# A change to a kernel

A Trainium2 kernel in raw Bass. Each change is traced through the code before it is run; then its result is given, and at the end why.

## The inputs

From the reference program:

~~~python
D_MODEL = 2048
BATCH = 1
SEQ = 256
DEPTH = 1
CHUNK = 64
Q_BLOCK = 128
SSM_WIDTH = 1024
SSM_GROUP = 16
SSM_GROUPS = SSM_WIDTH // SSM_GROUP
SSM_STATE = 64
ATTN_WIDTH = 1024
N_HEADS = 8
HEAD_DIM = ATTN_WIDTH // N_HEADS // 2
V_DIM = 2 * HEAD_DIM
IN_WIDTH = SSM_WIDTH + 3 * ATTN_WIDTH + 2 * D_MODEL
_FF_RAW = -(-8 * D_MODEL // 3)
D_FF = -(-_FF_RAW // 256) * 256
N_BUCKETS = 32
MAX_DISTANCE = 128
RMS_EPS = 1e-6
SUBLN_EPS = 1e-5
DEPTH_2 = 2
CONV_DIM = 512
CONV_K = 3
MLA_HEADS = 8
QK_NOPE = 128
QK_ROPE = 64
QK_HEAD = QK_NOPE + QK_ROPE
V_DIM_2 = 128
MLA_DIM = MLA_HEADS * V_DIM_2
Q_LORA = 512
KV_LORA = 256
ROPE_THETA = 10000.0
RWKV_HEADS = 8
RWKV_N = 64
RWKV_DIM = RWKV_HEADS * RWKV_N
DECAY_LORA = 64
A_LORA = 64
RWKV_SHIFT_SIZES = (RWKV_DIM, DECAY_LORA, RWKV_DIM, RWKV_DIM, A_LORA)
RWKV_SHIFT_DIM = 3 * RWKV_DIM + DECAY_LORA + A_LORA
RWKV_GN_EPS = 64e-5
MIX_DIM = CONV_DIM + MLA_DIM + RWKV_DIM
IN_TOTAL = sum(IN_SIZES)
LN_EPS = 1e-5
def setup_inputs(seed=0):
    out = dict(first_inputs(seed))
    for name, value in second_inputs(seed + 1).items():
        if name != "x":
            out[name + "_2"] = value
    return out
def setup_inputs(seed=0):
    import zlib
    import numpy as np
    out = dict(_drawn_inputs(seed))
    spreads = {}
    factors = {'norm1_w': 2.839,
     'lam_re': 64.0,
     'lam_im': 33.704,
     'log_step': 23.081,
     'ssm_b_re': 45.528,
     'ssm_b_im': 45.331,
     'ssm_c_re': 47.096,
     'ssm_c_im': 47.136,
     'b_glu': 8.0,
     'q_norm_w': 5.386,
     'k_norm_w': 5.582,
     'lambda_k1': 2.677,
     'lambda_k2': 4.225,
     'subln_w': 5.797,
     'norm2_w': 3.679,
     'q_norm_g_2': 8.0,
     'kv_norm_g_2': 8.0,
     'rwkv_w0_2': 3.111,
     'rwkv_w2_2': 5.172,
     'rwkv_k_k_2': 64.0,
     'rwkv_k_a_2': 5.894,
     'rwkv_gn_g_2': 46.576,
     'rwkv_gn_b_2': 48.081}
    for name, (base, spread) in spreads.items():
        noise = np.random.default_rng([zlib.crc32(name.encode()), seed]).standard_normal(out[name].shape)
        drawn = base * np.exp(spread * noise) if base else spread * noise
        out[name] = __import__('jax').numpy.asarray(drawn.astype(out[name].dtype))
    for name, factor in factors.items():
        out[name] = (out[name] * factor).astype(out[name].dtype)
    return out
~~~

## The kernel

This version passes the check below. Parts that the changes do not touch are left out, as marked.

~~~python
from contextlib import ExitStack
import numpy as np
import concourse.bass as bass
from concourse import mybir
F32 = mybir.dt.float32
F32R = mybir.dt.float32r
I32 = mybir.dt.int32
ALU = mybir.AluOpType
ACT = mybir.ActivationFunctionType
AXX = mybir.AxisListType.X
MUL, ADD, SUB, MAX = ALU.mult, ALU.add, ALU.subtract, ALU.max
T = 256
# ... lines 13 to 18 left out
ARENA = 52900
# ... lines 20 to 53 left out
class Marks:
    def __init__(self, sem, *names):
        self.sem, self.per, self.made_so_far = sem, len(names), 0
        self.at = {n: i + 1 for i, n in enumerate(names)}
    def __call__(self, name, turn=0):
        return self.sem, self.per * turn + self.at[name]
    def made(self, name, turn=0):
        self.made_so_far += 1
        assert self.made_so_far == self.per * turn + self.at[name], (name, turn)
        return self.sem
class Job:
    def __init__(self, name, W, pieces, KT, home, tokens=False, first=0):
        self.name, self.W, self.pieces, self.KT = name, W, pieces, KT
        self.home, self.tokens, self.first = home, tokens, first
class Pace:
    def __init__(self, ends):
        self.ends, self.t, self.due, self.cap = ends, 0, 0.0, 0
    def go(self, n):
        a, self.t = self.t, max(self.t, min(self.t + n, self.cap))
        return range(a, self.t)
    def share(self, w):
# ... lines 75 to 77 left out
        return self.go(n)
    def until(self, name):
        return self.go(max(self.ends[name] - self.t, 0))
# ... lines 81 to 103 left out
def program(nc, A, out, ctx):
    def sem(name):
        return ctx.enter_context(nc.semaphore(name))
    def marks(name, *names):
        return Marks(sem(name), *names)
    arena = ctx.enter_context(nc.sbuf_tensor("arena", [128, ARENA], F32))
# ... lines 110 to 117 left out
    kept = nc.dram_tensor("kept", (2, 2, 128, 2048), F32, kind="Internal").ap()
    at = [0]
    def place(name, n, kind=F32):
        o = at[0]
        at[0] += -(-n // 8) * 8
        assert at[0] <= ARENA, (name, at[0])
# ... lines 124 to 127 left out
    def alloc(name, n):
        return place(name, n)[:, :]
# ... lines 130 to 146 left out
    M = {k: cst[:, 128 * i:128 * i + 128] for i, k in enumerate(MATS[:4])}
    M.update({k: cst[:, NFIRST + 128 * i:NFIRST + 128 * i + 128] for i, k in enumerate(MATS[4:])})
    iota, reset = cst[:, 512:512 + T], cst[:, 512 + T:512 + 3 * T]
    K = {k: cst[:, 512 + 3 * T + i:512 + 3 * T + i + 1] for i, k in enumerate(COLS)}
# ... lines 151 to 156 left out
    xt = v3(alloc("xt", 4096), 2)
# ... lines 158 to 168 left out
    at[0] = (ARENA - 384) // 8 * 8
# ... lines 170 to 172 left out
    def param(key, pieces):
# ... lines 174 to 177 left out
        for m, c, vec in pieces:
            rows_.append((prow[nrow // 128][nrow % 128:nrow % 128 + m, c:c + vec.shape[0] // m],
# ... lines 180 to 190 left out
    for l in range(2):
# ... lines 192 to 196 left out
        assert PC[f"muw{l}"] == PC[f"mu{l}"] + 12
    for k, n, vec in (("w0", 4, A["rwkv_w0_2"]), ("a0", 4, A["rwkv_a0_2"]), ("kk", 4, A["rwkv_k_k_2"]),
# ... lines 199 to 201 left out
                      ("kvg", 2, A["kv_norm_g_2"]), ("lng", 16, A["ln_g_2"]), ("lnb", 16, A["ln_b_2"])):
        param(f"{k}0", [(2 * n, 0, vec.rearrange("l a -> (l a)"))])
        PC[f"{k}1"] = PC[f"{k}0"] + n
    assert nrow <= 256
    at[0] = PHASE
# ... lines 207 to 224 left out
    at[0] = UNITS
    sets = [{k: alloc(f"u_{k}{i}", n) for k, n in (("fr", 512), ("co", 512), ("si", 512), ("zi", 1024), ("z", 1024), ("p", 1024))}
            for i in range(2)]
    turns = [(s["zi"], s["p"]) for s in sets] + [(xt[:, i, 0:1024], xt[:, i, 1024:2048]) for i in range(2)]
    at[0] = SCR
# ... lines 230 to 235 left out
    at[0] = QK
    YP = Pair("YP", 2048)
    at[0] = AFTER
# ... lines 239 to 242 left out
    at[0] = PHASE
    FF = Pair("FF", 44 * T)
    gt = [alloc(f"gt{i}", 512) for i in range(4)]
    at[0] = (ARENA - 1024) // 8 * 8
    ang, nn, cosT, sinT = alloc("ang", T), alloc("nn", T), alloc("cosT", T), alloc("sinT", T)
    at[0] = (ARENA - 1024) // 8 * 8
    csq = alloc("csq", 2 * T)
    at[0] = PHASE
    mixT = v3(flat(xt), 16)
# ... lines 252 to 254 left out
    rg, wa, kpe = v3(alloc("rg", 1024), 4), alloc("wa", T), alloc("kpe", T)
    ckv, cq = v3(alloc("ckv", 512), 2), v3(alloc("cq", 1024), 4)
    mg, cu = v3(alloc("mg", 2048), 8), v3(alloc("cu", 1024), 4)
    cy = mixT[:, 0:4, :]
    LOCAL = at[0]
    RB, wide = [], []
    for c in range(2):
        wide.append(alloc(f"r_AQ{c}", 1024))
        b = {"SA": alloc(f"r_SA{c}", 1024)}
        b["sg"], b["a"] = b["SA"][:, 0:512], b["SA"][:, 512:1024]
        b.update({k: alloc(f"r_{k}{c}", 512) for k in ("t0", "kk", "kp", "kb", "y", "bon")})
        b["cum"], b["t1"] = wide[c][:, 0:512], wide[c][:, 512:1024]
        b["AR"], b["PB"], b["PK"] = alloc(f"r_AR{c}", 1024), alloc(f"r_PB{c}", 1536), flat(mixT[:, 4 + 4 * c:8 + 4 * c, :])
        b["wc"], b["rn"], b["rv"] = alloc(f"r_wc{c}", 8), alloc(f"r_rn{c}", 8), alloc(f"r_rv{c}", 8)
        b["AQ"] = wide[c]
        b["bti"], b["kti"], b["bh"], b["kh"], b["Vt"], b["KH"] = b["a"], b["sg"], b["kb"], b["kk"], b["y"], b["kp"]
        b["LA"], b["LB"], b["P"] = b["t0"], b["kk"], b["kb"]
        b["XX"] = b["SA"].rearrange("p (q k s) -> p q k s", q=2, k=2)
        b["X"], b["XT"] = b["XX"][:, :, 0, :], b["XX"][:, :, 1, :]
        b["AU"] = [pair(rx, c), pair(kx, c)]
        b["FT"], b["ST"], b["yo"], b["v"] = b["t0"], b["kk"], b["kb"], b["a"]
        RB.append(b)
    at[0] = LAYER
    MXr, MXc = Pair("MXr", 1024), Pair("MXc", 1024)
    at[0] = LOCAL
    qn, kn = v3(alloc("qn", 2048), 8), v3(alloc("kn", 2048), 8)
    vM2 = v3(alloc("vM2", 2048), 2)
    qp = v3(alloc("qp", 1024), 4)
    rtmp, kp2 = alloc("rtmp", 512), alloc("kp2", T)
    ME = [(alloc(f"mP{i}", 384), alloc(f"mpT{i}", 384), alloc(f"mst{i}", 8)) for i in range(2)]
    OWN = like_the_parts()
    CQ, CK = Pair("CQ", 1024), Pair("CK", 512)
    at[0] = OWN
# ... lines 288 to 293 stand in the diff
    endc = place("endc", 16, F32R)[:, :].rearrange("p (s t k) -> p s t k", s=2, t=2)
    jobs = []
    def add(name, W, pieces, KT, home, **kw):
        jobs.append(Job(name, W, pieces, KT, home, **kw))
    def cols(name, n, W, c0, KT, home, **kw):
        for c in range(n):
            add(f"{name}{c}", W, [(c0 + 512 * c, 512)], KT, home, **kw)
    w1 = A["w_in"][0]
    cols("u", 2, w1, 0, 16, "VV")
    cols("q", 2, w1, 1024, 16, "AA", tokens=True)
    cols("k", 2, w1, 2048, 16, "AA", tokens=True)
    cols("v", 2, w1, 3072, 16, "AV", tokens=True)
    cols("gs", 4, w1, 4096, 16, "AA", tokens=True)
    cols("ga", 4, w1, 6144, 16, "AA", tokens=True)
    cols("glu", 2, A["w_glu"][0], 0, 8, "AA")
    cols("pa", 4, A["w_proj_attn"][0], 0, 8, "VV", tokens=True)
    cols("ps", 4, A["w_proj_ssm"][0], 0, 8, "VV", tokens=True)
    cols("wo", 4, A["w_out"][0], 0, 16, "VV", tokens=True)
    for c in range(11):
        add(f"fg{c}", A["w_ffn_gate"][0], [(512 * c, 512)], 16, "AA", tokens=True)
        add(f"fu{c}", A["w_ffn_up"][0], [(512 * c, 512)], 16, "VV", tokens=True)
    cols("fd", 4, A["w_ffn_down"][0], 0, 44, "VV", tokens=True)
    for l in range(2):
        W, Wq, Wk = A["w_in_2"][l], A["w_uq_2"][l], A["w_ukv_2"][l]
        add(f"misc{l}", W, [(4416, 64), (5504, 64), (2816, 64), (2816, 64), (2560, 256)], 16, "VA")
        for name, c, home in (("rk", 4480, "VV"), ("rv", 4992, "VV"), ("rr", 3904, "VV"), ("cq", 2048, "AV"),
                              ("rg", 5568, "AA"), ("cc", 512, "AV"), ("ch", 1024, "VV"), ("cg", 1536, "AA"),
                              ("mg0", 2880, "AA")):
            add(f"{name}{l}", W, [(c, 512)], 16, home)
        add(f"pq{l}", Wq, [(192 * i + 128, 64) for i in range(8)], 4, "AV")
        for c in range(2):
            add(f"nq{c}{l}", Wq, [(192 * (4 * c + i), 128) for i in range(4)], 4, "AV")
        for c in range(2):
            add(f"kn{c}{l}", Wk, [(256 * (4 * c + i), 128) for i in range(4)], 2, "AV")
        for c in range(2):
            add(f"vn{c}{l}", Wk, [(256 * (4 * c + i) + 128, 128) for i in range(4)], 2, "AV", tokens=True)
        for name, c, home in (("mg1", 3392, "AA"), ("cb", 0, "VV")):
            add(f"{name}{l}", W, [(c, 512)], 16, home)
        for c in range(4):
            add(f"xo{c}{l}", A["w_out_2"][l], [(512 * c, 512)], 16, "VV", first=12, tokens=True)
    STEP, PIECE, ENDS, OF, NA, NV, na, nv, filled = [], [], {}, {}, {}, {}, 0, 0, [0] * RAW
    for i, j in enumerate(jobs):
        j.banks = (0, 1) if i % 2 == 0 else (2, 3)
        for m in range(0, j.KT, 2):
            k, p = (j.first + m) % j.KT, len(PIECE)
            filled[p % RAW] += 16 * len(j.pieces)
            PIECE.append((j, k, filled[p % RAW], m + 2 == j.KT))
            STEP += [(j, k, p, 0, m == 0), (j, k + 1, p, 1, False)]
        OF[j.name], ENDS[j.name], j.over = j, len(STEP), len(PIECE)
        j.freed = []
        for h in j.home:
            na, nv = na + (h == "A"), nv + (h == "V")
            j.freed.append((h, na if h == "A" else nv))
        NA[j.name], NV[j.name] = na, nv
    NP = len(PIECE)
    s_raw = [sem(f"s_raw{i}") for i in range(RAW)]
    s_ones, s_cst, s_pos, s_n1, s_par = sem("s_ones"), sem("s_cst"), sem("s_pos"), sem("s_n1"), sem("s_par")
    s_x = [sem(f"s_x{c}") for c in range(4)]
# ... lines 352 to 357 stand in the diff
    s_evA, s_evV, s_fence = sem("s_evA"), sem("s_evV"), sem("s_fence")
    EV = {"A": s_evA, "V": s_evV}
    def freed(j, i):
        h, n = OF[j].freed[i]
        return EV[h], n
    def emptied(e, name):
        e.wait_ge(s_evA, NA[name])
        e.wait_ge(s_evV, NV[name])
    def over(name):
        return s_mm, OF[name].over
# ... lines 368 to 374 stand in the diff
    ENDING = [(3, 0), (3, 1)] + [(c, t) for c in range(3) for t in range(2)]
    RSA, RSV = marks("rstd_a", "s"), marks("rstd_v", "r")
    NST, NHI, NLV = marks("n_st", "s"), marks("n_hi", "h"), marks("n_lo", "l")
    PCP, PCV, ZERO = marks("pc_t", "c1", "c2"), marks("pc_v", "c1", "c2", "fix"), marks("zero", "z")
    SSP, SLT, SA = marks("ssm_p", "x"), marks("ssm_t", "lam"), marks("ssm_a", "dt", "mag", "fa", "cs")
    SV = marks("ssm_v", "li", "th", "tmp", "n1", "n2", "f1", "f2", "f3", "f4", "f5", "t2", "den", "rd", "nr", "u2",
               "fr0", "v2", "fi0", "fi", "re2", "re", "im2", "im", "bp")
    BPJ, CPJ, WTR = marks("bproj", "b"), marks("cproj", "c"), marks("wtr", "t")
    TA, WT, GEL = marks("turn_a", "p", "w", "co"), marks("wt", "w"), marks("gelu", "g")
    TU, ROT, YV = marks("turn_v", "st"), marks("rot", "z", "zi"), marks("ssm_y", "y")
    SCN = marks("scan", "s", "si", "co")
    DP, DA, DB, DN = marks("tbl", "t"), marks("dn_sq", "q"), marks("dn_t", "t"), marks("dn_v", "n")
    DQ, DR, DC = marks("dn_root", "s"), marks("dn_rec", "x", "c", "r"), marks("dn_c", "c")
    def qk_block(m):
        x = qT if m < 4 else kT
        return x[:, 512 * (m % 4):512 * (m % 4) + 512]
    DL, DLA = marks("lam_v", "l1", "l2", "l3", "lam", "hb"), marks("lam_a", "e")
    SC, EXP, TR, PT, OVP = marks("sc", "m0", "m1"), marks("exp", "e0", "e1"), marks("ptr", "t"), marks("pT", "p"), marks("pv", "o")
    DS = marks("soft", "mx0", "mx1", "rc0", "rc1", "lm", "e1", "p")
    OE, OSD, OQ, ONP, ONV = marks("o_a", "o"), marks("o_sd", "s"), marks("o_sq", "q"), marks("o_t", "n"), marks("o_v", "r", "o")
    HALF, HLF = ("xo30", "xo31"), marks("half", "h")
    YSA, YSV, ASA, ASV = marks("y_hi", "h"), marks("y_lo", "l"), marks("a_hi", "h"), marks("a_lo", "l")
    GV, GA, YSL = marks("glu_v", "g"), marks("glu_hi", "h"), marks("glu_lo", "l")
    GSP, MTN, MSA, MSV = marks("m_p", "a"), marks("m_turn", "t"), marks("m_hi", "h"), marks("m_lo", "l")
    FTN, FSA, FSV = marks("f_turn", "t"), marks("f_hi", "h"), marks("f_lo", "l")
    ROV, ROA = marks("ang_v", "c", "f", "n1", "n2", "c1", "c2", "c3", "s", "m"), marks("ang_a", "sin", "abs", "cos")
    MV, MA = marks("misc_v", "w1", "w2"), marks("misc_a", "t")
    SH, CH, CG = marks("shift", "a", "b", "c", "d"), marks("conv", "a", "b", "c"), marks("cgate", "g")
    BXA, BXV, RXA, RXV = marks("c_hi", "h"), marks("c_lo", "l"), marks("r_hi", "h"), marks("r_lo", "l")
    CQA, CQP = marks("c_sq", "q0", "q1", "k0"), marks("c_sum", "q", "k")
    RPE, RV_, RPO = marks("rope_t", "r"), marks("rope_v", "a", "d"), marks("rope_p", "c")
    MSC, MEX, MTR, MPT, MOV = marks("msc", "s"), marks("mexp", "e"), marks("mtr", "t"), marks("mpT", "p"), marks("mpv", "o")
    MX, MS = marks("msoft_x", "mx"), marks("msoft", "rc", "p")
# ... lines 408 to 432 left out
    def _(e):
        def quarter(c):
            w = slice(512 * c, 512 * c + 512)
            for t in range(2):
                e.dma_start(xt[:, t, w], A["x"][0, 128 * t:128 * t + 128, w]).then_inc(s_x[c], 16)
# ... lines 438 to 455 left out
        for i, name in enumerate(("lam_re", "lam_im")):
            e.dma_start(lam[i][0:32, :], A[name][0].rearrange("(n q) p -> n (q p)", q=2)).then_inc(s_s5, 16)
        e.dma_start(step, A["log_step"][0].partition_broadcast(128)).then_inc(s_s5, 16)
        bv = lambda n: A[n][0].rearrange("(n q) p c -> q p n c", q=2)
        cv = lambda n: A[n][0].rearrange("g c p -> (g c) p").rearrange("(i q) p -> q i p", q=128)
        for p in range(4, NP):
# ... lines 462 to 471 left out
            elif p == 17:
                e.dma_start(posi[:, :], A["positions_2"][0].partition_broadcast(128)).then_inc(s_pos, 16)
                e.dma_start(cst[:, NFIRST:NCONST], A["consts"][:, NFIRST:NCONST]).then_inc(s_cst, 16)
            for l, name in enumerate(("fd3", "xo30")):
# ... lines 476 to 480 left out
        for m, (c, t) in enumerate(ENDING):
            e.wait_ge(*OUT("o", m))
            e.dma_start(out[0, 128 * t:128 * t + 128, 512 * c:512 * c + 512], xr[:, t, 512 * c:512 * c + 512]).then_inc(s_out, 16)
        e.wait_ge(s_out, 16 * 8)
    @blk.tensor
    def _(e):
        at, taken = Pace(ENDS), {}
# ... lines 488 to 493 left out
        def operand(j, k):
            n, l = j.name[:-1], j.name[-1]
            if j.name == "u0" and k % 2 == 0:
                e.wait_ge(*NL("l", k // 2))
            elif j.name == "fg0" and k % 2 == 0:
                e.wait_ge(*NL("l", 8 + k // 2))
# ... lines 500 to 509 left out
            elif n == "misc" and k % 2 == 0:
                e.wait_ge(*NL("l", 16 + 8 * int(l) + k // 2))
# ... lines 512 to 522 left out
        def moving(j, k):
# ... lines 524 to 536 left out
            if n[:2] == "xo":
                return MXc.tile(k) if k < 4 else MXa.tile(k - 4) if k < 12 else MXr.tile(k - 12)
            return XX.tile(k)
        def step(t):
            j, k, p, i, first = STEP[t]
            end, w = t + 1 == ENDS[j.name], wp[p % PARTS]
            if first:
                for m, b in enumerate(j.banks):
# ... lines 545 to 560 left out
            elif j.tokens:
# ... lines 562 to 575 left out
        def main(steps):
            for t in steps:
                step(t)
# ... lines 579 to 581 left out
        def turned_x(stage, g):
            b, n = 4 + g % 4, 8 * stage + g
            bank(b, *(LY("y", g) if stage == 3 else NL("l", n)))
# ... lines 585 to 588 left out
            else:
                e.wait_ge(*LX("x", 2 * (g // 2) + 1))
            for k in range(2):
                for t in range(2):
                    src, o = (xr if stage == 3 else xt)[:, t, 256 * g + 128 * k:256 * g + 128 * k + 128], 256 * k + 128 * t
# ... lines 594 to 615 left out
        def entered(stage):
            for g in range(10):
# ... lines 618 to 623 left out
                if g > 1:
                    main(at.go(2))
# ... lines 626 to 652 left out
        def s_result(i):
            bank(6, *YV("y", i))
            e.wait_ge(*SCN("co", 2 * i + 1))
            for m, (w, x, part) in enumerate(((0, 0, 0), (1, 0, 1), (2, 1, 1), (1, 1, 0))):
# ... lines 657 to 661 left out
        for t in range(16):
# ... lines 663 to 668 left out
            for part in range(2):
                for k in range(2):
                    rows = slice(32 * (r + k), 32 * (r + k) + 32)
# ... lines 672 to 680 left out
        main(at.go(4))
# ... lines 682 to 691 left out
        def d_scores(c, u):
# ... lines 693 to 695 left out
            rows = (slice(0, 64), slice(64, 128))
            for m in range(2):
                bank(4 + m, *DS(f"mx{m}", k))
            for m, rw in enumerate(rows):
                mm(B[4 + m][:, 0:128], qh[rw, 0, h, :], kh[rw, 0, h, :], True, False)
            for m, rw in enumerate(rows):
# ... lines 702 to 732 left out
        main(at.go(10))
        main(at.until("ga3"))
        at.limit("wo3")
        for c in range(4):
            main(at.until(f"ps{c}"))
            main(at.go(6))
            turned_m(c)
        for c in range(4):
# ... lines 741 to 743 left out
            main(at.go(6))
            turned_x(1, 2 * c)
            turned_x(1, 2 * c + 1)
        for c in range(11):
            main(at.until(f"fu{c}"))
            main(at.go(6))
            turned_f(c)
        for c in range(4):
# ... lines 752 to 754 left out
            main(at.go(6))
            turned_x(2, 2 * c)
            turned_x(2, 2 * c + 1)
        def r_stage(l, c, i):
# ... lines 759 to 763 left out
            half = (slice(0, 64), slice(64, 128))
            def blocks(z, left, right):
                for m in range(8):
                    w = slice(64 * m, 64 * m + 64)
# ... lines 768 to 771 left out
            def crossing(o, L, R, to):
                for n in range(4):
                    for q in range(2):
                        w = slice(64 * n, 64 * n + 64)
# ... lines 776 to 868 left out
            elif 9 <= i < 19:
                lev = (i - 8) // 2
                bank(a, *V_(f"xt{lev}", l))
                bank(b, *V_(f"xt{lev}", l))
# ... lines 873 to 878 left out
                for q in range(2):
                    for n in range(4):
                        w, o = slice(64 * n, 64 * n + 64), 256 + 64 * n
                        for h in half:
                            last = mm(B[a + q][h, o:o + 64], v3(X["P"], 2)[h, q, w], X["XT"][h, q, w], n == 0, n == 3)
                last.then_inc(P_.made(f"xt{lev}", l), 1)
# ... lines 885 to 907 left out
            elif i == 21:
# ... lines 909 to 911 left out
                for n in range(4):
                    w = slice(64 * n, 64 * n + 64)
# ... lines 914 to 958 left out
        for l in range(2):
# ... lines 960 to 972 left out
            main(at.go(6))
# ... lines 974 to 984 left out
            for what, u in MLA_TURNS:
                for c in range(2):
                    h, k = MLA_HEADS[c][u], 8 * l + 2 * u + c
                    P, pT, _ = ME[c]
                    if what == "S" and c == 0:
                        two = [(B[4 + i], MLA_HEADS[i][u], slice(64 * (MLA_HEADS[i][u] % 2), 64 * (MLA_HEADS[i][u] % 2) + 64)) for i in range(2)]
                        e.wait_ge(*RV_("d", 3 * l + 2))
                        for i, (b, g, _) in enumerate(two):
# ... lines 993 to 997 left out
                        for i, (b, g, rw) in enumerate(two):
# ... lines 999 to 1020 left out
        emptied(e, "cb1")
# ... lines 1022 to 1026 left out
        for n, (c, t) in enumerate(ENDING[2:]):
            if n > 2:
                e.wait_ge(*OUT("o", n - 1))
            w = slice(512 * c, 512 * c + 512)
# ... lines 1031 to 1033 left out
    def _(e):
        at = Pace(ENDS)
        tt, ts, stt = e.tensor_tensor, e.tensor_scalar, e.scalar_tensor_tensor
# ... lines 1037 to 1044 left out
        def evac(j):
# ... lines 1046 to 1076 left out
            elif n in ("wo", "fd"):
                c = int(l)
                for i in range(2):
                    if j.name in HALF:
                        e.wait_ge(*(over(j.name) if i else HLF("h", HALF.index(j.name))))
                    x = xt[:, i, 512 * c:512 * c + 512]
# ... lines 1083 to 1138 left out
            elif n in ("xo0", "xo1", "xo2", "xo3"):
                c, l = int(n[2]), int(l)
                e.wait_ge(s_xr[c], 16 * (l + 1))
                for i in range(2):
                    if j.name in HALF:
                        e.wait_ge(*(over(j.name) if i else HLF("h", HALF.index(j.name))))
                    x = xr[:, i, 512 * c:512 * c + 512]
# ... lines 1146 to 1148 left out
                    e.bn_stats(bns[:, 6 * m:6 * m + 6], xr[:, i, 512 * c:512 * c + 512]).then_inc(LNS.made("b", 8 * l + 2 * c + i), 1)
                    if l and c < 3:
                        e.wait_ge(*LNS("b", 8 * l + 2 * c + i))
                        e.wait_ge(s_lg[c], 16)
                        tt(x, x, lng[:, 512 * c:512 * c + 512], MUL).then_inc(LXG.made("g", 2 * c + i), 1)
        def main(steps):
            for t in steps:
                j, _, p, i, _ = STEP[t]
                if i:
                    if p + 3 < NP and not (t + 1 == ENDS[j.name] and j.name == "xo30"):
                        split(p + 3)
                    if t + 1 == ENDS[j.name]:
                        evac(j)
        def norm(key, x, wkey, dst, fence=0):
# ... lines 1163 to 1169 left out
            for i in range(n + 1):
# ... lines 1171 to 1181 left out
                if i > 1:
                    main(at.go(2))
# ... lines 1184 to 1194 left out
        def rest_of_x(stage, g):
            n, b, w = 8 * stage + g, B[4 + g % 4], slice(512 * g, 512 * g + 512)
            e.wait_ge(*NH("h", n))
            if stage < 2:
                for k in range(2):
                    w = slice(512 * g + 256 * k, 512 * g + 256 * k + 256)
# ... lines 1201 to 1204 left out
            last.then_inc(NL.made("l", n), 1)
# ... lines 1206 to 1209 left out
        for g in range(10):
# ... lines 1211 to 1218 left out
            if g > 1:
                main(at.go(2))
# ... lines 1221 to 1322 left out
        for t in range(16):
# ... lines 1324 to 1354 left out
            for k in range(2):
                for part in range(2):
                    h = slice(512 * k + 256 * part, 512 * k + 256 * part + 256)
# ... lines 1358 to 1364 left out
        main(at.go(4))
# ... lines 1366 to 1378 left out
        def d_scores(c, u):
# ... lines 1380 to 1399 left out
            for q, w in ((0, slice(0, 128)), (1, slice(128, 384))):
# ... lines 1401 to 1403 left out
            for q, w in ((0, slice(0, 128)), (1, slice(128, 384))):
# ... lines 1405 to 1424 left out
        main(at.go(10))
# ... lines 1426 to 1431 left out
        for c in range(4):
            main(at.until(f"ps{c}"))
            main(at.go(6))
# ... lines 1435 to 1437 left out
        for c in range(4):
# ... lines 1439 to 1441 left out
            main(at.go(6))
# ... lines 1443 to 1446 left out
        def gated(c):
            main(at.until(f"fu{c}"))
            main(at.go(6))
# ... lines 1450 to 1455 left out
        main(at.go(4))
# ... lines 1457 to 1464 left out
        for i, c in enumerate((C1, C2, C3)):
# ... lines 1466 to 1473 left out
        for c in range(4):
# ... lines 1475 to 1477 left out
            main(at.go(6))
            rest_of_x(2, 2 * c)
            rest_of_x(2, 2 * c + 1)
        def r_stage(l, c, i):
# ... lines 1482 to 1541 left out
            elif 9 <= i < 19 and i % 2 == 0:
# ... lines 1543 to 1545 left out
                e.wait_ge(*P_(f"xt{lev}", l))
                e.wait_ge(*V_("xs" if lev == 1 else f"xt{lev - 1}", l))
                if lev < 5:
                    tt(v3(X["SA"], 2), v3(X["SA"], 2), v3(banks[:, 2048 + 1024 * c:3072 + 1024 * c], 2), ADD).then_inc(V_.made(f"xt{lev}", l), 1)
                else:
                    tt(X["XT"], X["XT"], both(4 + 2 * c, 256), ADD).then_inc(V_.made("xt5", l), 1)
            elif i == 19:
                e.wait_ge(*P_("au1", l))
                e.tensor_copy(X["AU"][1], b).then_inc(V_.made("au1", l), 1)
            elif i == 20:
                e.wait_ge(*G_("ft", l))
                R = X["AR"].rearrange("p (n h a s) -> p n h a s", n=4, h=2, a=2)
                for h, z in ((0, a), (1, b)):
                    e.wait_ge(*P_(f"rf{h}", l))
                    x, f_ = R[:, :, h, 1, :], by_chunk(X["FT"])[:, :, h, :]
                    tt(x, x, by_chunk(z)[:, :, 0, :], ADD).then_inc(V_.made(f"rp{h}", l), 1)
                    tt(f_, f_, by_chunk(z)[:, :, 1, :], ADD).then_inc(V_.made(f"ft{h}", l), 1)
            elif 21 <= i < 24:
                m = i - 21
                e.wait_ge(*P_(f"s{m}", l))
                e.tensor_copy(X["ST"][:, 128 * m:128 * m + 128], (a, b, a)[m][:, 256 + 128 * (m // 2):384 + 128 * (m // 2)]).then_inc(V_.made(f"s{m}", l), 1)
            elif i == 25:
                e.wait_ge(*P_("mean", l))
                stt(out=X["yo"], in0=a, scalar=-1.0 / 64, in1=X["yo"], op0=MUL, op1=ADD).then_inc(V_.made("yc", l), 1)
            elif i == 26:
                e.wait_ge(*A_("sd", l))
                e.reciprocal(X["rv"], X["rv"]).then_inc(V_.made("rv", l), 1)
            elif i == 27:
                e.wait_ge(*P_("vr", l))
                for j in range(2):
                    x, g = own(X["yo"], "gng", j)
                    last = stt(out=x, in0=x, scalar=g, in1=a[:, 256 * j:256 * j + 256], op0=MUL, op1=MUL)
                last.then_inc(V_.made("g1", l), 1)
                e.wait_ge(*V_("g1", l))
                for j in range(2):
                    x, g = own(X["yo"], "gnb", j)
                    last = stt(out=x, in0=x, scalar=g, in1=X["bon"][:, 256 * j:256 * j + 256], op0=ADD, op1=ADD)
                last.then_inc(V_.made("g2", l), 1)
                main(at.until(f"rg{l}"))
# ... lines 1585 to 1590 stand in the diff
            main(at.until(f"rr{l}"))
            e.wait_ge(s_evV, NV[f"rr{l}"])
            e.wait_ge(s_kept, 16 * (l + 1))
            for c, i, w in rwkv_turns():
                r_stage(l, c, i)
                main(at.share(w))
            main(at.until(f"cg{l}"))
            main(at.go(2))
            e.wait_ge(*CQP("k", l))
            e.wait_ge(s_evA, NA[f"cq{l}"])
            norm(f"cq{l}", cq, f"qg{l}", CQ, 6 + 3 * l)
            main(at.go(2))
            norm(f"ck{l}", ckv, f"kvg{l}", CK)
            at.limit(f"cb{l}")
            main(at.until(f"nq0{l}"))
            e.wait_ge(*ROA("cos"))
            for i in range(3):
                n, turn = 2 if i < 2 else 1, 3 * l + i
                d = pair(qp, i) if i < 2 else kp2
                w3 = lambda a: a.rearrange("p (n t) -> p n t", n=n)
                e.wait_ge(*RPE("r", turn))
                if i:
                    e.wait_ge(*RV_("d", turn - 1))
                tt(w3(rtmp[:, 0:256 * n]), w3(B[4 + i][:, 0:256 * n]), wide3(sinT, n, 256), MUL).then_inc(RV_.made("a", turn), 1)
                e.wait_ge(*RPO("c", turn))
                e.wait_ge(*RV_("a", turn))
                tt(d, d, rtmp[:, 0:256 * n], ADD).then_inc(RV_.made("d", turn), 1)
            main(at.until(f"vn1{l}"))
            for i in range(2):
                e.wait_ge(*RXA("h", 2 * l + i))
                lo(MXr.lo(512 * i, 512 * i + 512), pair(mixT, 6 + i), MXr.hi_f(512 * i, 512 * i + 512)).then_inc(RXV.made("l", 2 * l + i), 1)
            main(at.share(2))
            sc = 192.0 ** -0.5
# ... lines 1624 to 1632 left out
                e.wait_ge(*MEX("e", k))
                e.reciprocal(st[:, 2:4], st[:, 2:4]).then_inc(MS.made("rc", k), 1)
                e.wait_ge(*MS("rc", k))
                ts(P[:, 0:128], P[:, 0:128], st[:, 2:3], None, MUL)
                ts(P[:, 128:384], P[:, 128:384], st[:, 3:4], None, MUL).then_inc(MS.made("p", k), 1)
            def gated_o(c, u):
                i = MLA_HEADS[c][u] // 2
                e.wait_ge(s_evA, NA[f"mg{i // 2}{l}"])
                e.wait_ge(*MOV("o", 8 * l + 2 * u + c))
                tt(pair(mixT, 2 + i), B[6 + c], pair(mg, i), MUL).then_inc(MOE.made("o", 4 * l + i), 1)
            def low_o(c, u):
                i = MLA_HEADS[c][u] // 2
                e.wait_ge(*MXA("h", 4 * l + i))
                lo(MXa.lo(512 * i, 512 * i + 512), pair(mixT, 2 + i), MXa.hi_f(512 * i, 512 * i + 512)).then_inc(MXV.made("l", 4 * l + i), 1)
            for what, u in MLA_TURNS:
                if what == "S":
                    highest(0, u)
                    highest(1, u)
                    if u == 2:
                        gated_o(0, 1)
                        gated_o(1, 1)
                    divided(0, u)
                    divided(1, u)
                    if u == 2:
                        low_o(0, 1)
                        low_o(1, 1)
                for c in range(2):
                    if what == "O" and u == 3:
                        main(at.until(f"mg1{l}"))
                        gated_o(c, 3)
                        low_o(c, 3)
                    main(at.share(MLA_SHARE[what]))
# ... lines 1665 to 1677 stand in the diff
                last = e.bn_aggr(mv[:, 2 * i:2 * i + 2], bns[:, 24 * i:24 * i + 24])
            last.then_inc(LNR.made("m", l), 1)
            e.wait_ge(*LNA("s", l))
            e.reciprocal(rs[:, 4:6], rs[:, 4:6]).then_inc(LNR.made("r", l), 1)
            e.wait_ge(*LNR("r", l))
            if l == 0:
                at.limit("mg01")
                for g in range(10):
                    c = (g + 1) // 2
                    if g < 8 and (g == 0 or g % 2):
                        for t in range(2):
                            if c < 4:
                                x = xr[:, t, 512 * c:512 * c + 512]
                                ts(x, x, mv[:, 2 * t:2 * t + 1], rs[:, 4 + t:5 + t], SUB, MUL).then_inc(LX.made("x", 2 * c + t), 1)
                    if g == 1:
                        split(OF["xo30"].over + 2)
                    if 1 <= g < 9:
                        rest_of_x(3, g - 1)
                    if g > 1:
                        main(at.go(2))
        e.wait_ge(*FIN("one"))
        stt(out=ends[:, 0:2], in0=v3(mv[:, 0:4], 2)[:, :, 0], scalar=-1.0, in1=rs[:, 4:6], op0=MUL, op1=MUL).then_inc(FIN.made("f"), 1)
        e.wait_ge(*FIN("f"))
        e.tensor_copy(endc[:, :, :, 0], ends[:, 0:2].unsqueeze(1).broadcast_to([128, 2, 2])).then_inc(FIN.made("h"), 1)
        e.wait_ge(*FIN("h"))
        tt(endc[:, 0, :, 2], ends[:, 0:2], endc[:, 0, :, 0].bitcast(F32), SUB).then_inc(FIN.made("c"), 1)
        for m, (c, t) in enumerate(ENDING):
# ... lines 1705 to 1711 stand in the diff
                stt(out=x, in0=x, scalar=rs[:, 4 + t:5 + t], in1=lnb[:, w], op0=MUL, op1=ADD).then_inc(OUT.made("o", m), 1)
            else:
                e.wait_ge(*LXG("g", 2 * c + t))
                e.wait_ge(*FNW("w", m - 2))
                stt(out=x, in0=x, scalar=rs[:, 4 + t:5 + t], in1=B[5 + (m - 2) % 3], op0=MUL, op1=ADD).then_inc(OUT.made("o", m), 1)
    @blk.scalar
    def _(e):
        at = Pace(ENDS)
        def act(o, x, func, bias=0.0, scale=1.0):
            return e.activation(o, x, func, bias=bias, scale=scale)
        def hi(d, src):
            return act(d, src, ACT.Copy)
        def split(p):
            r, q = slot_of(p)
            e.wait_ge(s_raw[r], PIECE[p][2])
            if p >= PARTS:
                e.wait_ge(s_mm, p - PARTS + 1)
            hi(wp[q].hi(0, 1024), raw[r]).then_inc(s_hi, 1)
        def squares(stage, at_, i, x):
            n = 8 * stage + i
            if n > 1:
                e.wait_ge(*XQ("q", n - 2))
            e.activation(sqr[i % 2], x, ACT.Square, bias=0.0, scale=1.0, accum_out=ss[:, at_:at_ + 1]).then_inc(XQ.made("q", n), 1)
        def roots(stage):
            e.wait_ge(*XS("s", stage))
            act(rs[:, 2:4], rs[:, 0:2], ACT.Sqrt, bias=K["eps6"], scale=1.0 / 2048).then_inc(XA.made("s", stage), 1)
        def rounded_x(stage, g):
            n, b, w = 8 * stage + g, B[4 + g % 4], slice(512 * g, 512 * g + 512)
            e.wait_ge(*XTR("t", n))
            if stage < 2:
                for k in range(2):
                    last = act(XX.hi(512 * g + 256 * k, 512 * g + 256 * k + 256), b[:, 256 * k:256 * k + 256], ACT.Identity,
# ... lines 1744 to 1746 left out
            else:
                if g > 1:
                    e.wait_ge(*NL("l", n - 2))
# ... lines 1750 to 1756 left out
        def evac(j):
            n, l = j.name[:-1], j.name[-1]
            b = [B[x] for x in j.banks]
            if n not in ("u", "pa", "ps", "wo", "fd", "rk", "rv", "rr", "ch", "cb") and n[:2] not in ("fu", "xo"):
# ... lines 1761 to 1765 left out
            elif n in ("q", "k"):
                for i in range(2):
# ... lines 1768 to 1771 left out
                    for h in range(8):
                        w = slice(64 * h, 64 * h + 64)
# ... lines 1774 to 1805 left out
            elif n == "wo":
                c = int(l)
                for i in range(2):
                    e.wait_ge(s_evV, j.freed[i][1])
                    squares(1, 4 * i + c, 2 * c + i, xt[:, i, 512 * c:512 * c + 512])
# ... lines 1811 to 1825 left out
        def main(steps):
            for t in steps:
                j, _, p, i, _ = STEP[t]
                if i:
                    if p + 3 < NP:
                        split(p + 3)
                    if t + 1 == ENDS[j.name]:
                        evac(j)
        def root(b, D, eps, ev):
            act(rsd[:, 0:256], B[b][:, 0:256], ACT.Sqrt, bias=eps, scale=1.0 / D).then_inc(RSA.made("s", ev), 1)
        def norm(key, b, D, dst, fence=0):
# ... lines 1837 to 1843 left out
            for i in range(n + 1):
# ... lines 1845 to 1848 left out
                if i > 1:
                    main(at.go(2))
# ... lines 1851 to 1856 left out
        for g in range(10):
# ... lines 1858 to 1863 left out
            if g < 8:
                c, t = g // 2, g % 2
                e.wait_ge(s_x[c], 32)
                squares(0, 4 * t + c, g, xt[:, t, 512 * c:512 * c + 512])
# ... lines 1868 to 1873 left out
            if g > 1:
                main(at.go(2))
# ... lines 1876 to 1878 left out
        for q in range(2):
            rows = slice(64 * q, 64 * q + 64)
# ... lines 1881 to 1937 left out
        main(at.go(4))
# ... lines 1939 to 1978 left out
        main(at.go(10))
# ... lines 1980 to 1984 left out
        for c in range(4):
            main(at.until(f"ps{c}"))
            main(at.go(6))
# ... lines 1988 to 1990 left out
        for c in range(4):
# ... lines 1992 to 1994 left out
            main(at.go(6))
# ... lines 1996 to 1999 left out
        def gated(c):
            main(at.until(f"fu{c}"))
            main(at.go(6))
# ... lines 2003 to 2008 left out
        main(at.go(4))
# ... lines 2010 to 2016 left out
        for c in range(4):
# ... lines 2018 to 2020 left out
            main(at.go(6))
            rounded_x(2, 2 * c)
            rounded_x(2, 2 * c + 1)
        def r_stage(l, c, i):
            X, a, b = RB[c], B[4 + 2 * c], B[5 + 2 * c]
            P_, V_, A_, G_ = RT[c], RV[c], RA[c], RG[c]
            if i == 0:
                for key, z, s, bias in (("l1", a, "sg", "w0"), ("l2", b, "a", "a0")):
                    e.wait_ge(*P_(key, l))
                    for j in range(2):
                        w = slice(256 * j, 256 * j + 256)
# ... lines 2032 to 2077 left out
        for l in range(2):
            at.limit(f"mg0{l}")
            main(at.until(f"rr{l}"))
            for c, i, w in rwkv_turns():
                if c == 0 and i == 0:
                    e.wait_ge(s_kept, 16 * (l + 1))
# ... lines 2084 to 2092 left out
            main(at.go(2))
            e.wait_ge(*CQP("q", l))
            norm(f"cq{l}", 4, 512.0, CQ, 6 + 3 * l)
            main(at.go(2))
# ... lines 2097 to 2138 left out
            e.wait_ge(*LNR("m", l))
            act(rs[:, 4:6], v3(mv[:, 0:4], 2)[:, :, 1], ACT.Sqrt, bias=K["eps5"], scale=1.0).then_inc(LNA.made("s", l), 1)
            if l == 0:
                at.limit("mg01")
                for g in range(10):
                    if g < 8:
                        rounded_x(3, g)
                    if g > 1:
                        main(at.go(2))
# ... lines 2148 to 2150 left out
    def _(e):
        at = Pace(ENDS)
        tt = e.tensor_tensor
        def main(steps):
            for t in steps:
                j = STEP[t][0]
                if t + 1 < ENDS[j.name]:
                    continue
                n, l = j.name[:-1], j.name[-1]
                if n == "ps":
                    c = int(l)
                    for i in range(2):
                        m = 2 * c + i
                        e.wait_ge(s_evV, j.freed[i][1])
                        tt(pair(sgs(c), i), pair(sgs(c), i), pair(sga, m), ADD).then_inc(GSP.made("a", m), 1)
                elif n == "cg":
                    for i in range(2):
                        e.wait_ge(s_evA, j.freed[i][1])
                        tt(pair(cy, i), pair(cy, i), pair(cu, i), MUL).then_inc(CG.made("g", 2 * int(l) + i), 1)
# ... lines 2170 to 2175 left out
        for i, name in enumerate(("lambda_q1", "lambda_k1", "lambda_q2", "lambda_k2")):
            e.dma_start(lamv[:, i, :], A[name][0].partition_broadcast(128)).then_inc(s_at, 16)
# ... lines 2178 to 2180 left out
        for q in range(2):
            w = slice(64 * q, 64 * q + 64)
# ... lines 2183 to 2201 left out
        e.dma_start(xt, A["x"][0].rearrange("(t p) c -> p t c", p=128)).then_inc(s_back, 16)
# ... lines 2203 to 2211 left out
        main(at.go(10))
# ... lines 2213 to 2217 left out
        tokens = lambda a: a.rearrange("t p c -> p t c")
        e.wait_ge(*freed("fd3", 1))
        e.dma_start(tokens(kept[0]), xt).then_inc(s_kept, 16)
# ... lines 2221 to 2234 left out
            elif i == 2:
                e.wait_ge(*V_("kk", l))
                e.wait_ge(*A_("em", l))
                tt(AR[:, :, 0:64], n8(X["kk"]), n8(X["sg"]), MUL).then_inc(G_.made("at", l), 1)
                e.wait_ge(*V_("kp", l))
                e.wait_ge(*A_("ei", l))
                e.wait_ge(*G_("at", l))
                tt(X["kti"], X["kp"], X["cum"], MUL).then_inc(G_.made("kti", l), 1)
                e.wait_ge(*V_("kb", l))
                tt(X["kh"], X["kp"], X["t1"], MUL).then_inc(G_.made("kh", l), 1)
            elif i == 7:
                e.wait_ge(*V_("pk1", l))
                tt(n4(X["XT"][:, 0, :]), n4(X["LA"][:, 0:256]), wide3(eye, 4, 64), ADD).then_inc(G_.made("xt0", l), 1)
                e.wait_ge(*A_("tk", l))
                mask(1)
            elif 9 <= i < 17 and i % 2:
                lev = (i - 7) // 2
                e.wait_ge(*P_("q" if lev == 1 else f"p{lev - 1}", l))
                if lev == 1:
                    e.wait_ge(*G_("xt0", l))
                mask(lev + 1)
            elif 9 <= i < 17:
                main(at.share(1))
            elif i == 17:
                e.wait_ge(*P_("p4", l))
                tt(n8(X["FT"]), wide3(eye, 8, 64), X["wc"].unsqueeze(2).broadcast_to([128, 8, 64]), MUL).then_inc(G_.made("ft", l), 1)
            elif i == 25:
                e.wait_ge(*V_("yc", l))
                tt(X["v"], X["yo"], X["yo"], MUL).then_inc(G_.made("v", l), 1)
            elif i == 27:
                main(at.until(f"rg{l}"))
        e.wait_ge(s_cst, 16)
        for l in range(2):
            at.limit(f"mg0{l}")
            main(at.until(f"rr{l}"))
            e.wait_ge(s_evV, NV[f"rk{l}"])
            for c, i, w in rwkv_turns():
                r_stage(l, c, i)
                main(at.share(w))
            main(at.until(f"cg{l}"))
            e.drain().then_inc(s_fence, 1)
            e.wait_ge(s_fence, 6 + 3 * l)
            at.limit(f"cb{l}")
            main(at.until(f"vn1{l}"))
            e.wait_ge(*ROA("cos"))
            emptied(e, f"pq{l}")
            for i in range(3):
                n, turn = 2 if i < 2 else 1, 3 * l + i
                x, d = (pair(qp, i), pair(qp, i)) if i < 2 else (kpe, kp2)
                w3 = lambda a: a.rearrange("p (n t) -> p n t", n=n)
                e.wait_ge(*RPE("r", turn))
                tt(w3(d), w3(x), wide3(cosT, n, 256), MUL).then_inc(RPO.made("c", turn), 1)
            main(at.share(2))
            at.limit(f"cb{l}")
            for what, u in MLA_TURNS:
                for c in range(2):
                    if what == "O" and u % 2:
                        main(at.until(f"mg{HEADS[c][u] // 4}{l}"))
                    main(at.share(MLA_SHARE[what]))
            main(at.until(f"cb{l}"))
            e.wait_ge(s_kept, 16 * (l + 1))
            e.wait_ge(*MXV("l", 4 * l + 3))
            if l:
                e.wait_ge(*over("cb1"))
                for i, name in enumerate(("ln_g_2", "ln_b_2") * 2):
                    e.dma_start(g4[i:i + 1, :], A[name][1:2, :]).then_inc(s_gb2, 16)
            for c in range(4):
                w = slice(512 * c, 512 * c + 512)
# ... lines 2303 to 2324 stand in the diff
       "positions_2", "w_in_2", "conv_w_2", "q_norm_g_2", "w_uq_2", "kv_norm_g_2", "w_ukv_2", "rwkv_mu_2",
       "rwkv_w0_2", "rwkv_w2_2", "rwkv_a0_2", "rwkv_a2_2", "rwkv_k_k_2", "rwkv_k_a_2", "rwkv_r_k_2", "rwkv_gn_g_2",
       "rwkv_gn_b_2", "w_out_2", "ln_g_2", "ln_b_2"]
def kernel(**inputs):
    import concourse.bacc as bacc
    from concourse.bass_utils import run_bass_kernel_spmd
    nc = bacc.Bacc("TRN2", target_bir_lowering=False, num_devices=1)
    arrays, aps = {"consts": constants()}, {}
    for name in INS:
        arrays[name] = np.ascontiguousarray(inputs[name])
    for name, a in arrays.items():
        aps[name] = nc.dram_tensor(name, a.shape, mybir.dt.from_np(a.dtype), kind="ExternalInput").ap()
    out = nc.dram_tensor("result", (1, 256, 2048), F32, kind="ExternalOutput").ap()
    build(nc, aps, out)
    r = run_bass_kernel_spmd(nc, [arrays], core_ids=[0])
    return r.results[0]["result"]
~~~

## The check

Each version is built for the chip and then run in the instruction-level simulator with its race detector on. The run must end, and the outputs must be finite and agree with the reference within bounds. A version can fail by a data race, a semaphore race, a deadlock, NaN or inf, wrong values, a read of memory that it has not written, or a refusal by the build. The simulator fills memory that was never written with NaN and refuses most reads of bytes that still belong to an earlier tile. The race detector takes semaphore waits and drains, with what follows from them, as order. Queue order serves between TensorE's matmuls and transposes, except in the row-tile case below; on another engine it does not order a compute instruction's write after an earlier compute instruction's read, whatever the distance. It also counts as data races, when nothing orders them, two engines on one PSUM bank and 32-partition quadrant, reads included; two matmuls from different row tiles of one tiling mode into one bank and quadrant; and two Pool instructions in which different Q7 cores both read or both write the same 16 partitions, the cores being counted from each operand's start partition. A wait on an engine's compute instruction covers its earlier compute instructions. Most reads of SBUF or PSUM bytes last written under another tensor's name are refused, padding included.

## Change 1, to the kernel above

~~~diff
--- before.py
+++ after.py
@@ -288,6 +288,11 @@
     MXa = Pair("MXa", 2048)
     at[0] = LOCAL
     xr, lng, lnb = v3(alloc("xr", 4096), 2), alloc("lng", 2048), alloc("lnb", 2048)
+    first_rows = [alloc("first_rows0", 1024)]
+    assert at[0] <= OWN
+    at[0] = OWN + 4096
+    first_rows.append(alloc("first_rows1", 1024))
+    assert at[0] <= ARENA - 1024
     at[0] = XX_AT
     g4, ends, crow = alloc("g4", 2048), alloc("ends", 8), place("crow", 512, F32R)[:, :]
     G4 = Pair("G4", 2048)
@@ -352,6 +357,7 @@
     s_back, s_s5, s_at, s_tp, s_sk, s_hb, s_lora, s_out = (sem("s_back"), sem("s_s5"), sem("s_at"), sem("s_tp"), sem("s_sk"), sem("s_hb"), sem("s_lora"),
                                              sem("s_out"))
     s_c5, s_b5 = sem("s_c5"), sem("s_b5")
+    s_fr = [sem(f"s_fr{i}") for i in range(2)]
     s_gb2, s_lg = sem("s_gb2"), [sem(f"s_lg{c}") for c in range(4)]
     s_kept, s_gb, s_xr = sem("s_kept"), sem("s_gb"), [sem(f"s_xr{c}") for c in range(4)]
     s_hi, s_lo, s_mm = sem("s_hi"), sem("s_lo"), sem("s_mm")
@@ -368,7 +374,7 @@
     XQ, XS, XA, XD = marks("x_sq", "q"), marks("x_sum", "s"), marks("x_root", "s"), marks("x_diag", "r", "d")
     XRP, XR = marks("x_row_t", "p"), marks("x_row", "r")
     XTR, NH, NL, LY = marks("x_turn", "t"), marks("x_hi", "h"), marks("x_lo", "l"), marks("ln_y", "y")
-    LNS, LNR, LX, YT = marks("ln_stat", "b"), marks("ln_mv", "m", "r"), marks("ln_x", "x"), marks("y_tok", "m", "b")
+    LNS, LNR, LX, YM, YA = marks("ln_stat", "b"), marks("ln_mv", "m", "r"), marks("ln_x", "x"), marks("y_times", "m"), marks("y_affine", "b")
     LNA, OA, OUT = marks("ln_root", "s"), marks("out_a", "a"), marks("out_v", "o")
     FIN, FNT, FNA, FNW = marks("fin_c", "one", "l", "f", "h", "c"), marks("fin_t", "t"), marks("fin_row", "g", "r"), marks("fin_w", "w")
     LXG = marks("ln_xg", "g")
@@ -1585,6 +1591,18 @@
                 e.wait_ge(*V_("g2", l))
                 e.wait_ge(s_evA, NA[f"rg{l}"])
                 tt(pair(mixT, 6 + c), X["yo"], pair(rg, c), MUL).then_inc(V_.made("out", l), 1)
+        def kept_rows(c):
+            main(at.until(f"xo{c - 1}1" if c else "cb1"))
+            main(at.go(6))
+            e.wait_ge(s_xr[c], 32)
+            e.wait_ge(s_fr[c % 2], 32 * (c // 2 + 1))
+            for op, i in ((MUL, 0), (ADD, 1)):
+                for t in range(2):
+                    if i:
+                        e.wait_ge(*YM("m", 2 * c + t))
+                    x = xr[:, t, 512 * c:512 * c + 512]
+                    last = tt(x, x, first_rows[c % 2][:, 512 * i:512 * i + 512], op)
+                    last.then_inc(YA.made("b", 2 * c + t) if i else YM.made("m", 2 * c + t), 1)
         e.wait_ge(s_cst, 16)
         for l in range(2):
             at.limit(f"mg0{l}")
@@ -1665,13 +1683,16 @@
             main(at.until(f"cb{l}"))
             at.limit(f"xo3{l}")
             if l:
-                main(at.until("xo11"))
+                kept_rows(0)
+                kept_rows(1)
                 main(at.go(4))
                 for k in range(4):
                     last = e.memset(endc[:, :, :, k].bitcast(F32), 1.0 if k == 1 else 0.0)
                 last.then_inc(FIN.made("one"), 1)
                 e.wait_ge(*FNA("g"))
                 lo(G4.l[0:4, :], g4[0:4, :], G4.hi_f(0, 2048)[0:4, :]).then_inc(FIN.made("l"), 1)
+                kept_rows(2)
+                kept_rows(3)
             main(at.until(f"xo3{l}"))
             for i in range(2):
                 e.wait_ge(*LNS("b", 8 * l + 6 + i))
@@ -1705,7 +1726,7 @@
             w = slice(512 * c, 512 * c + 512)
             x = xr[:, t, w]
             if c == 3:
-                e.wait_ge(s_gb, 16 * 12)
+                e.wait_ge(s_gb, 16 * 4)
                 e.wait_ge(s_lg[3], 16)
                 stt(out=x, in0=x, scalar=mv[:, 2 * t:2 * t + 1], in1=lng[:, w], op0=SUB, op1=MUL).then_inc(OA.made("a", t), 1)
                 e.wait_ge(*OA("a", t))
@@ -2303,22 +2324,19 @@
                 if c:
                     e.wait_ge(*over(f"xo{c - 1}{l}"))
                 e.dma_start(xr[:, :, w], tokens(kept[l])[:, :, w]).then_inc(s_xr[c], 16)
-                e.dma_start(lng[:, w], A["ln_g_2"][l, w].partition_broadcast(128)).then_inc(s_lg[c] if l else s_gb, 16)
-                e.dma_start(lnb[:, w], A["ln_b_2"][l, w].partition_broadcast(128)).then_inc(s_gb, 16)
+                if l:
+                    if c > 1:
+                        e.wait_ge(*YA("b", 2 * c - 3))
+                    for i, name in enumerate(("ln_g_2", "ln_b_2")):
+                        e.dma_start(first_rows[c % 2][:, 512 * i:512 * i + 512], A[name][0, w].partition_broadcast(128)).then_inc(s_fr[c % 2], 16)
+                    e.dma_start(lng[:, w], A["ln_g_2"][l, w].partition_broadcast(128)).then_inc(s_lg[c], 16)
+                    e.dma_start(lnb[:, w], A["ln_b_2"][l, w].partition_broadcast(128)).then_inc(s_gb, 16)
             at.limit(f"xo3{l}")
             main(at.until(f"xo3{l}"))
             if l == 0:
                 at.limit("mg01")
-                e.wait_ge(*NL("l", 31))
-                e.wait_ge(s_gb, 16 * 8)
-                for m in range(8):
-                    c, t = m // 2, m % 2
-                    w = slice(512 * c, 512 * c + 512)
-                    tt(xt[:, t, w], xr[:, t, w], lng[:, w], MUL).then_inc(YT.made("m", m), 1)
-                    e.wait_ge(*YT("m", m))
-                    tt(xt[:, t, w], xt[:, t, w], lnb[:, w], ADD).then_inc(YT.made("b", m), 1)
-                e.wait_ge(*YT("b", 7))
-                e.dma_start(tokens(kept[1]), xt).then_inc(s_kept, 16)
+                e.wait_ge(*LX("x", 7))
+                e.dma_start(tokens(kept[1]), xr).then_inc(s_kept, 16)
 INS = ["x", "norm1_w", "w_in", "lam_re", "lam_im", "log_step", "ssm_b_re", "ssm_b_im", "ssm_c_re", "ssm_c_im", "ssm_d",
        "w_glu", "b_glu", "q_norm_w", "k_norm_w", "lambda_q1", "lambda_k1", "lambda_q2", "lambda_k2", "subln_w",
        "w_proj_ssm", "w_proj_attn", "w_out", "rel_bias", "norm2_w", "w_ffn_gate", "w_ffn_up", "w_ffn_down",
~~~

### Trace

1. The diff in order.
 - Arena: `first_rows[0]`, 1024 words after `lnb`; `first_rows[1]`, 1024 words at `OWN + 4096`; two asserts.
 - Semaphores: `s_fr[0..1]` are new; `YT` is split into `YM` and `YA`.
 - VectorE: new `kept_rows(c)` applies layer 0's gain and bias to reloaded `xr`. It is called for c = 0, 1 before the `FIN` work and c = 2, 3 after it; `main(at.until("xo11"))` is gone there.
 - The final `s_gb` wait goes from 192 to 64.
 - Pool, l=0: no `lng`/`lnb` loads, no `tt` into `xt`, no `NL("l", 31)` wait. `kept[1]` is stored from `xr` after `LX("x", 7)`.
 - Pool, l=1: loads `first_rows`, with a `YA` wait for c > 1.

2. Space. After `LOCAL` come `xr` 4096, `lng` 2048, `lnb` 2048, then the new 1024, ending at LOCAL+9216. The MLA list is qn 2048, kn 2048, vM2 2048, qp 1024, rtmp 512, kp2 256 and two ME sets of 776, which is 9488. `OWN` comes from `like_the_parts()` (body left out) after those allocations, so 9216 fits under it unless it steps back. The second buffer ends near LOCAL+9488+5120 = 14608 plus alignment. Each RB set is 1024+1024+3072+1024+1536+24 = 7704, two are 15408, already held from `LOCAL`. RB must coexist with the angle tables at the top of the arena, so OWN+5120 should lie below that limit. The base itself is left out, so the exact total cannot be formed.

3. Aliases of the new rows. Does `first_rows[0]`, LOCAL+8192 to 9216, hit live MLA scratch? It covers the tail of mP0, mpT0, mst0, mP1 and most of mpT1. Pool issues the DMA after `e.wait_ge(*MXV("l", 4 * l + 3))`. That increment follows VectorE's `gated_o`, which waits `MOV("o", ...)` for both c, so the matmuls reading mpT are done and the transposes of mP before them. `first_rows[1]` begins where `MXa` ends (`Pair("MXa", 2048)` takes hi and lo, 4096 words), so the xo operands stay intact. Below it lie finished RB buffers. Both rows lie in `arena` and are written under their own names before being read.

4. Storing `kept[1]` from `xr`. All eight `LX.made("x", 2 * c + t)` precede it: c = 0 to 3, t = 0, 1, last index 7. What overwrites `xr` while the DMA reads? Layer 1's RB buffers share `LOCAL`. VectorE waits `s_kept` at 16*(l+1) = 32 before `r_stage`, and ScalarE does at c=0, i=0. Pool's stages follow VectorE marks. The evacuations of rk, rv and rr come before that printed wait, and their destinations are left out. In the earlier version Pool's `tt` read the same `xr` until `YT`, and only `s_kept` announced that. No hidden line can name `YT`, since the diff removes it without touching one. Any overlapping evacuation therefore had to wait on `s_kept` already, and the new DMA completes under the same count. That closes it.

5. The removed `NL("l", 31)` wait. It stood ahead of Pool's `tt` from `xr` into `xt`, which are gone; `LX("x", 7)` now orders the store's read of `xr` after VectorE's writes. TensorE's transposes of `xr` are covered for later writers: VectorE passes `NH` and ScalarE `XTR` for every group before layer 1. Storing `xr` is only a read beside them.

6. Counts. `s_kept` is 16 and then 32, and Pool waits 32 before reloading `kept[1]`. `s_xr[c]` reaches 32 at l=1, as `kept_rows` asks. `s_gb` now gets four `lnb` loads, 64 = 16*4, matching. `s_lg[c]` stays at one load. `s_fr[0]` gets 32 at c=0 and 32 at c=2; the waits are 32*(0+1) and 32*(1+1). The second pair is issued after `YA("b", 1)`, made after the first wait passed, so no early fill mixes the counts. `s_fr[1]` behaves the same way with `YA("b", 3)`. `YM` and `YA` are each made in order 0 to 7, so the `made` assert holds. Three semaphores are added.

7. `kept_rows` itself. The two `MUL` write `x`, and each `ADD` waits its `YM`. Rows are read after `s_fr`. Arithmetic: stored (x-mean)*rstd, times gain, plus bias, gives the former `kept[1]`. Operands are fp32 SBUF on VectorE, legal. The DMA uses the `partition_broadcast` form of `lng`.

8. Evacuation of `xo{c}1` updates the same `x`, yet waits on no `YA`. Is the read after write ordered? The Trainium skill's VectorE page says same-engine order alone does not make it safe. `kept_rows(c)` sits after six steps of the job: pieces b, b+1, b+2 trigger splits b+3 to b+5. Splits b+6 and b+7 are issued later on VectorE. The job has KT = 16, hence pieces b to b+7, and `over(name)` needs TensorE past b+7, whose low part is VectorE's later split. So the evacuation's wait covers the `ADD`. For xo31 the first half waits `HLF`; its matmuls are left out, but a complete half sum needs piece b+7 too.

9. Pool and VectorE cycle. VectorE at c=1 waits `s_xr[1]`, issued after `over("xo01")`. VectorE has split all of xo01 and six steps of xo11, so TensorE gets there. Pool at c=2 waits `over("xo11")` and `YA("b", 1)`. `YA` 1 comes from `kept_rows(0)`, which needs only c=0 loads. VectorE reaches `kept_rows(2)` after evacuating xo11. c=3 is alike. No cycle.

10. The moved `FIN` part. VectorE formerly waited `FNA("g")` four steps into xo21; now it does so 6+4 = 10 steps into xo11. With xo21's first piece called B, it has split through B-1. Could ScalarE reach its `g` only later? Its lines are left out. If it stands at the end of xo11, its last split is B+2, waiting `s_mm` at B+3-PARTS. With PARTS of 3 or more that is at most B, which TensorE reaches with pieces through B-1. The raw slot of B+2 needs VectorE's split of B+2-RAW, available for RAW of 3 or more. Only four or more steps into xo21, with four slots, would the loop close: split B+4 would need piece B consumed, and its low part waits behind VectorE's `FNA` wait. The printed lines do not show that placement.

11. `endc` is cleared earlier, in XX's area. `kept_rows(1)` has already evacuated xo01, whose `over` wait follows cb1's matmuls, the last readers of `XX`. `G4.l` comes later still.

12. Weighing. Counts, values, aliases and read-after-write order close. The riskiest new access is the xo evacuation of rows changed by `kept_rows`, closed by `over(name)` through the later splits. The open risks are a hang at `e.wait_ge(*FNA("g"))`, should ScalarE produce it well into xo21, and then the unseen base of the arena assert. The forecast is a pass.

Verdict before the run: it passes the check (chance of passing: 72 in 100).

### Result

The version failed with a data race.

~~~text
RaceCondition: Single-core race (core 0)
WRITE(r_kk0_174) without proper synchronization with prior op READ(xr_214) that updates s_kept to 32, but this WRITE only waited on s_kept >= 16. The prior op is SDMA packets on SWDGE queue 0 (qPoolDynamic) engines 0,1,2,3,4,5,6,7,8,9,10,11,12,13,14,15 (#44 on engine 0).
Prior Instruction I-24877 :  PL DMACopy wait:S[ln_x]>=8 out=[dt.float32@kept_set+524288:[[2048, 128], [262144, 2], [1, 2048]]] in=[dt.float32@xr_214_set:[[4096, 128], [2048, 2], [1, 2048]]] queue=qPoolDynamic mode=Copy oob_is_err=True cce_op=AluOpType.bypass single_packet=False ant_dge_precooked=False  update:S[s_kept]+=16
Current Instruction I-24879 :  PL TensorScalarPtr wait:S[s_evV]>=91 out=[dt.float32@r_kk0_174_set:[[512, 128], [1, 256]]] in=[dt.float32@kx_162_set:[[1024, 128], [1, 256]], dt.float32@pcol_50_set+97:[[256, 128], [1, 1]]] op0=AluOpType.mult reverse0=False op1=AluOpType.bypass reverse1=False apply_transpose=False is_tensor_scalar_addr=False is_scalar_tensor_tensor=False is_tensor_tensor_scan=False negate_second_output=False 
~~~

## Trying a fix

The prior op, #44, is Pool's DMA from `xr` into `kept[1]` (offset 524288 = 2*128*2048); it raises `s_kept` to 32. The current op is Pool's first write of `r_kk0`, whose 512 words lie inside the 4096 of `xr`, both placed from `LOCAL`. Its `s_evV>=91` is `NV["rk1"]`: 60 through `fd3`, 28 in layer 0, 1 for `misc1`, 2 for `rk1`. That orders it after evacuations, not after the DMA that Pool only issued. VectorE and ScalarE wait for 32; Pool, whose `kk` write comes first, has just the 16 inherited. Storing from `xr` instead of `xt` set this off: `YT` had finished Pool's reads. Pool needs `s_kept` at 32 before its first stage; waiting there leaves main steps through `rr1` ahead of it.

~~~diff
--- before.py
+++ after.py
@@ -2290,4 +2290,5 @@
             main(at.until(f"rr{l}"))
             e.wait_ge(s_evV, NV[f"rk{l}"])
+            e.wait_ge(s_kept, 16 * (l + 1))
             for c, i, w in rwkv_turns():
                 r_stage(l, c, i)
~~~

With the wait, every Pool stage of layer 1 starts after the store has read `xr`; VectorE and ScalarE already wait likewise. The counts are 16 and 32, both stores are issued before their waits, and neither needs a later Pool stage, so no cycle arises. No space changes. What remains is the part this early race hid: the reused bytes of `first_rows`, and the earlier `FNA("g")` wait, whose ScalarE side is left out and could hang. Chance of passing: 77 in 100.

The patched version passed the check.

The run confirms that the added `s_kept` wait removes the race and that no other fault follows; it was not run on a chip. This is a cure: the read completes before Pool's layer-1 stages, which give up overlap with the store. No further place needs it. The count of 16 in the try is right, but the wait behind it is Pool's own: Pool runs `e.wait_ge(s_kept, 16 * (l + 1))` before loading `xr` at l=0. The stage line that writes `r_kk0` is left out of the print; the message shows that instruction and its waits.

## Why change 1 failed

The rule is that issuing a DMA does not order the issuing engine's later writes after the DMA's read. It comes from the message, and from the Trainium skill's page on DMA, where only the full semaphore count means completion. Before the change, `e.wait_ge(*YT("m", m))` closed Pool's own reads of `xr`, and the store read `xt`. A chip could store overwritten values in `kept[1]`; that is not run.

The trace in hindsight. Step 4 went wrong. It asked what overwrites `xr` during the DMA, named RB, then checked VectorE and ScalarE and closed Pool with "Pool's stages follow VectorE marks". No mark was traced for Pool's first write. The printed Pool loop goes from `main(at.until(f"rr{l}"))` to the `s_evV` wait to `r_stage(l, c, i)`, with no `s_kept`; the VectorE evacuation it waits for precedes VectorE's own `s_kept` wait, so it carries nothing about the store.

The step's inheritance argument, "Any overlapping evacuation therefore had to wait on `s_kept` already", speaks of evacuations and does not reach Pool's stages. Pool's old reads of `xr` were its own compute, and its old DMA read `xt`, which holds RB's `PK` through `mixT` but not `r_kk0`. The reader of `xr` had changed from Pool compute to an asynchronous queue. Step 12 carries the error on when it says that aliases close.

Step 6 counted `s_kept` only at the reload and never listed which engines wait for 32 before layer 1's scratch writes. Step 3 overstated one overlap: `mpT1` runs from LOCAL+9096 to 9480, so `first_rows[0]` covers only its first 120 words of 384, not most of it; the conclusion there does not change.

The possible hang of step 10 did not occur: the patched version keeps that `FIN` order and ends, in the simulator.

To carry over. When a DMA's source moves to a buffer whose space later becomes scratch, list every engine that writes that scratch, the issuing engine included, and find in each one's path what orders its first write after the DMA: here a wait on the DMA's full count, either its own or one that reaches it through a mark another engine makes after such a wait.
